# A change to a kernel

A Trainium2 kernel in raw Bass. Each change is traced through the code before it is run; then its result is given, and at the end why.

## The inputs

From the reference program:

~~~python
D_MODEL = 2048
BATCH = 1
SEQ = 256
DEPTH = 1
CTX_LEN = 256
GRID_W = 64
MLA_HEADS = 8
QK_NOPE_DIM = 128
QK_ROPE_DIM = 64
V_HEAD_DIM = 128
Q_LORA_RANK = 512
KV_LORA_RANK = 256
MLA_WIDTH = MLA_HEADS * V_HEAD_DIM
ATTN_SCALE = (QK_NOPE_DIM + QK_ROPE_DIM) ** -0.5
ROPE_BASE = 10000.0
Q_BLOCK = 128
CONV_WIDTH = D_MODEL - MLA_WIDTH
CONV_K = 3
Q_END = Q_LORA_RANK
KV_END = Q_END + KV_LORA_RANK
KR_END = KV_END + QK_ROPE_DIM
IN_COLS = KR_END + 3 * CONV_WIDTH
N_EXPERTS = 32
N_EXPERT_GROUPS = 4
TOPK_GROUPS = 2
TOP_K = 4
EXPERT_FF = 256
SHARED_FF = 512
ROUTED_SCALE = 2.5
N_MOD = 6
NORM_EPS = 1e-6
kernel_name = "hybrid_mla_shortconv_moe_dit_block"
_drawn_inputs = setup_inputs
def setup_inputs(seed: int = 0) -> dict:
    key = jax.random.key(seed)
    ks = jax.random.split(key, 26)
    f32 = jnp.float32
    def nrm(k, shape, s):
        return jax.random.normal(k, shape, f32) * s
    def gain(k, shape):
        return 1.0 + 0.02 * jax.random.normal(k, shape, f32)
    d = D_MODEL
    return {
        "x": nrm(ks[0], (BATCH, SEQ, d), 1.0),
        "c": nrm(ks[1], (BATCH, d), 1.0),
        "ctx": nrm(ks[2], (BATCH, CTX_LEN, d), 1.0),
        "c_ctx": nrm(ks[3], (d,), 1.0),
        "w_mod": nrm(ks[4], (DEPTH, d, N_MOD * d), 0.5 * d ** -0.5),
        "b_mod": nrm(ks[5], (DEPTH, N_MOD * d), 0.02),
        "attn_norm": gain(ks[6], (DEPTH, d)),
        "w_in": nrm(ks[7], (DEPTH, d, IN_COLS), d ** -0.5),
        "q_a_norm": gain(ks[8], (DEPTH, Q_LORA_RANK)),
        "w_q_b": nrm(ks[9], (DEPTH, Q_LORA_RANK, MLA_HEADS * (QK_NOPE_DIM + QK_ROPE_DIM)), Q_LORA_RANK ** -0.5),
        "kv_a_norm": gain(ks[10], (DEPTH, KV_LORA_RANK)),
        "w_kv_b": nrm(ks[11], (DEPTH, KV_LORA_RANK, MLA_HEADS * (QK_NOPE_DIM + V_HEAD_DIM)), KV_LORA_RANK ** -0.5),
        "conv_w": nrm(ks[12], (DEPTH, CONV_K, CONV_WIDTH), CONV_K ** -0.5),
        "o_norm_mla": gain(ks[13], (DEPTH, MLA_WIDTH)),
        "o_norm_conv": gain(ks[14], (DEPTH, CONV_WIDTH)),
        "w_out": nrm(ks[15], (DEPTH, d, d), d ** -0.5),
        "ffn_norm": gain(ks[16], (DEPTH, d)),
        "w_router": nrm(ks[17], (DEPTH, d, N_EXPERTS), d ** -0.5),
        "router_bias": nrm(ks[18], (DEPTH, N_EXPERTS), 0.01),
        "w_exp_gate": nrm(ks[19], (DEPTH, N_EXPERTS, d, EXPERT_FF), d ** -0.5),
        "w_exp_up": nrm(ks[20], (DEPTH, N_EXPERTS, d, EXPERT_FF), d ** -0.5),
        "w_exp_down": nrm(ks[21], (DEPTH, N_EXPERTS, EXPERT_FF, d), EXPERT_FF ** -0.5),
        "w_sh_gate": nrm(ks[22], (DEPTH, d, SHARED_FF), d ** -0.5),
        "w_sh_up": nrm(ks[23], (DEPTH, d, SHARED_FF), d ** -0.5),
        "w_sh_down": nrm(ks[24], (DEPTH, SHARED_FF, d), SHARED_FF ** -0.5),
        "final_norm": gain(ks[25], (d,)),
    }
def setup_inputs(seed=0):
    import zlib
    import numpy as np
    out = dict(_drawn_inputs(seed))
    spreads = {}
    factors = {'attn_norm': 3.251,
     'q_a_norm': 7.341,
     'o_norm_mla': 3.425,
     'o_norm_conv': 3.056,
     'final_norm': 2.717}
    for name, (base, spread) in spreads.items():
        noise = np.random.default_rng([zlib.crc32(name.encode()), seed]).standard_normal(out[name].shape)
        drawn = base * np.exp(spread * noise) if base else spread * noise
        out[name] = __import__('jax').numpy.asarray(drawn.astype(out[name].dtype))
    for name, factor in factors.items():
        out[name] = (out[name] * factor).astype(out[name].dtype)
    return out
~~~

## The kernel

This version passes the check below. Parts that the changes do not touch are left out, as marked.

~~~python
from contextlib import ExitStack
import numpy as np
import concourse.bass as bass
from concourse import mybir
from concourse.alu_op_type import AluOpType as ALU
ACT = mybir.ActivationFunctionType
AX = mybir.AxisListType
F32 = mybir.dt.float32
BF16 = mybir.dt.bfloat16
I32 = mybir.dt.int32
P = 128
D = 2048
T = 256
KC = D // P
HEADS, NOPE, ROPE, VD = 8, 128, 64, 128
QL, KVL = 512, 256
CW = D - HEADS * VD
KR0 = QL + KVL
CONV0 = KR0 + ROPE
NE, NG, FF = 32, 4, 256
EPS = 1e-6
SCALE = float(NOPE + ROPE) ** -0.5
GRID_W = 64
ROUTED_SCALE = 2.5
TOP_K = 4
SLOTS = 64
PASSES = T // SLOTS
BIG = 1e30
C_ID, C_ONE, C_ROTQ, C_DUP, C_ROTK = 0, 128, 256, 384, 512
C_COS, C_SIN, C_SEL2, C_SUM4, C_TRI, C_IOTA, C_LOW, C_HALF = 640, 896, 1152, 1160, 1192, 1320, 1384, 1400
NCONST = 1401
V_AN, V_QN, V_KN, V_CW, V_OM, V_OC, V_FN = 0, 16, 20, 22, 46, 54, 62
NVEC = 78
# ... lines 34 to 61 left out
def block_kernel(nc, x, c, ctx_in, c_ctx, w_mod, b_mod, attn_norm, w_in, q_a_norm, w_q_b, kv_a_norm, w_kv_b,
                 conv_w, o_norm_mla, o_norm_conv, w_out, ffn_norm, w_router, router_bias,
                 w_exp_gate, w_exp_up, w_exp_down, w_sh_gate, w_sh_up, w_sh_down, final_norm, consts, out):
    with ExitStack() as stack:
        def sb(name, shape, dt=F32):
            return stack.enter_context(nc.sbuf_tensor(name, shape, dt))
        def sem(name):
            return stack.enter_context(nc.semaphore(name))
# ... lines 70 to 81 left out
        conv = sb("conv", [P, 1540])
# ... lines 83 to 107 left out
        mslot = [ring[:, 3 * 4096 + 2048 * s:3 * 4096 + 2048 * (s + 1)].rearrange("p (k n) -> p k n", k=4)
                 for s in range(4)]
# ... lines 110 to 130 left out
        nT = nreg[:, :].rearrange("p (c t) -> p c t", c=KC)
        prob = [nreg[:, 0:512], nreg[:, 512:1024], nreg[:, 7680:8192]]
        pT = nreg[:, 1024:3072].rearrange("p (b k q) -> p b k q", b=2, k=4)
        gaB = nreg[:, 3072:5120]
# ... lines 135 to 150 left out
        before, iota = cst[:, C_TRI:C_TRI + P], cst[:, C_IOTA:C_IOTA + SLOTS]
        low = cst[:, C_LOW:C_LOW + NG * NG].rearrange("p (a b) -> p a b", a=NG)
        ps = stack.enter_context(nc.psum_tensor("ps", [P, 8, 512], F32))
        BANKS_C, BANKS_H, BANKS_B = (1, 0), (2, 3), (4, 0)
        SCORE_BANK = (0, 1, 6)
        hsum = tiny[:, 140:148].rearrange("p (t n) -> p t n", t=2)
        finsum = tiny[:, 148:156].rearrange("p (t n) -> p t n", t=2)
        negmax, rowsum, rowmax, inverse = (tiny[:, 128:131], tiny[:, 131:134], tiny[:, 134:137], tiny[:, 137:140])
        small_in, x_in, ctx_ld, wkr_in, router_in, gain_in = (sem("small_in"), sem("x_in"), sem("ctx_ld"), sem("wkr_in"),
                                                     sem("router_in"), sem("gain_in"))
# ... lines 161 to 164 left out
        zeroed, silu_c, small_T, small_done = sem("zeroed"), sem("silu_c"), sem("small_T"), sem("small_done")
        mod_rows, part_full, mod_cols, modT_done = (sem("mod_rows"), sem("part_full"), sem("mod_cols"),
                                                    sem("modT_done"))
        ctxs_ready = sem("ctxs_ready")
        xT_lat, xT_ctx = sem("xT_lat"), sem("xT_ctx")
        squares, xs_ready, amul_ready, xT_full, nT_lat, nT_ctx = (sem("squares"), sem("xs_ready"), sem("amul_ready"),
                                                                  sem("xT_full"), sem("nT_lat"), sem("nT_ctx"))
        q_full, q_out, q_sq = sem("q_full"), sem("q_out"), sem("q_sq")
        kv_full, kv_out, kv_sq = sem("kv_full"), sem("kv_out"), sem("kv_sq")
        kr_full, kr_sum, kr_mm, kr_done = (sem("kr_full"), sem("kr_sum"), sem("kr_mm"),
                                                   sem("kr_done"))
        stat_q, stat_kv, q_ready, kv_ready = (sem("stat_q"), sem("stat_kv"),
                                                        sem("q_ready"), sem("kv_ready"))
        conv_full, gc_out, u_out, y_out = sem("conv_full"), sem("gc_out"), sem("u_out"), sem("y_out")
        mods_ready, acc_done, bias_in = sem("mods_ready"), sem("acc_done"), sem("bias_in")
        proj_full, proj_act, proj_dve = sem("proj_full"), sem("proj_act"), sem("proj_dve")
        rot_full, qr_ready = sem("rot_full"), sem("qr_ready")
        csq, csq_used, msq, msq_used = sem("csq"), sem("csq_used"), sem("msq"), sem("msq_used")
        oc_ready, om_ready = sem("oc_ready"), sem("om_ready")
        score_full, neg_max, exp_done, p_ready = sem("score_full"), sem("neg_max"), sem("exp_done"), sem("p_ready")
        pT_full, pT_out, o_full, o_out = sem("pT_full"), sem("pT_out"), sem("o_full"), sem("o_out")
        wo_half, wo_full, h_part = sem("wo_half"), sem("wo_full"), sem("h_part")
        hsq, xh_ready, xh_act, hT_full, hT_act, hT_dve = (sem("hsq"), sem("xh_ready"), sem("xh_act"), sem("hT_full"), sem("hT_act"),
                                                  sem("hT_dve"))
        split_act, split_ready = sem("split_act"), sem("split_ready")
        rt_rows, rt_copied, rt_full, rt_sig, mask_ready, rank_full, rank_ready = (
            sem("rt_rows"), sem("rt_copied"), sem("rt_full"), sem("rt_sig"), sem("mask_ready"), sem("rank_full"),
            sem("rank_ready"))
        sh_gate, sh_up, sh_silu, sh_act, sh_down = (sem("sh_gate"), sem("sh_up"), sem("sh_silu"), sem("sh_act"),
                                                          sem("sh_down"))
        gu_in = [sem(f"gu_in{q}") for q in range(4)]
        gu_used = [sem(f"gu_used{q}") for q in range(4)]
        down_in = [sem(f"down_in{n}") for n in range(4)]
# ... lines 198 to 219 left out
        def k_of(s, k):
            return slot[s].rearrange("p (k n) -> p k n", k=k)
        FIRST = 0
        MOD_ORDER = [g for s in range(4) for g in (s, s + 4)]
        MOD_SLOTS = [(0, 1), (2, 5)]
        SETS = 4
        W_OUT = [(n, half) for n in range(4) for half in (1, 0)]
        USES = 7
        WO_USE = [((2, 0, 1)[j % 3], USES + j // 3 + 1) for j in range(len(W_OUT))]
        ATT_GROUP, OUT_GROUP = 16, 20
        SUM_AT = {5: 17, 9: 18, 13: 19}
        SH_SLOT = (0, 1, 2, 0, 4, 5)
        SH_USE = (11, 10, 11, 12, 1, 2)
        block = stack.enter_context(nc.Block())
        @block.sync
        def _(sp):
# ... lines 236 to 255 left out
            sp.dma_start(wkr[:, :, :], wi[:, :, KR0:CONV0]).then_inc(wkr_in, 16)
            def load_group(n, g, slots_, freed=None):
                for q in range(4):
                    if freed:
                        freed(n, q)
                    sp.dma_start(slots_[q], wm[:, 4 * q:4 * q + 4, bass.ds(g * 512, 512)]).then_inc(m_full[q], 16)
            def freed_by_pe(n, q):
                if q == 3:
                    sp.wait_ge(mod_rows, n)
                elif n != 2:
                    sp.wait_ge(m_used[q], n - 2)
            def freed_by_dve(n, q):
                sp.wait_ge(acc_done, 16 * (n - 9) + (4 * q + 4))
            sp.wait_ge(xT_full, KC)
            for n in range(2, 8):
                load_group(n, MOD_ORDER[n], mslot, freed_by_pe)
            def load_conv(i, s, col):
                sp.dma_start(k_of(s, KC), wi[:, :, bass.ds(col + i * 256, 256)]).then_inc(w_full[s], 16)
            load_group(8, 12, mslot, freed_by_pe)
            sp.wait_ge(q_full, 2)
            load_conv(0, 0, CONV0 + CW)
            sp.wait_ge(q_full, 4)
            load_conv(0, 1, CONV0 + 2 * CW)
            sp.wait_ge(kv_full, 2)
            load_conv(0, 2, CONV0)
            load_group(9, 13, mslot, freed_by_dve)
            with sp.Fori(1, 4) as i:
                sp.wait_ge(conv_full, 6 * i - 4)
                load_conv(i, 0, CONV0 + CW)
                load_group(2 * i + 8, 2 * i + 12, mslot, freed_by_dve)
                sp.wait_ge(conv_full, 6 * i - 2)
                load_conv(i, 1, CONV0 + 2 * CW)
                load_group(2 * i + 9, 2 * i + 13, mslot, freed_by_dve)
                sp.wait_ge(conv_full, 6 * i)
                load_conv(i, 2, CONV0)
            for s in range(2):
                sp.wait_ge(conv_full, 20 + 2 * s)
                sp.dma_start(slot[s][:, 0:3072].rearrange("p (k n) -> p k n", k=4), wq[:, :, 768 * s:768 * s + 768])\
                  .then_inc(w_full[s], 16)
            sp.wait_ge(conv_full, 24)
            sp.dma_start(k_of(2, 2), wkv).then_inc(w_full[2], 16)
            sp.dma_start(wr[:, :, :], w_router[0].rearrange("(c p) n -> p c n", p=P)).then_inc(router_in, 16)
            sp.dma_start(rb[:, :], router_bias.to_broadcast([P, NE])).then_inc(router_in, 16)
            def load_out(j):
                (n, half), (s, use) = W_OUT[j], WO_USE[j]
                if j >= 3:
                    sp.wait_ge(wo_full if j % 2 == 0 else wo_half, (j - 3) // 2 + 1)
                sp.dma_start(k_of(s, 8), wo[:, 8 * half:8 * half + 8, 512 * n:512 * n + 512]).then_inc(w_full[s], 16)
            sp.wait_ge(conv_full, 24)
            sp.dma_start(gaB, b_mod[:, 2 * D:3 * D].to_broadcast([P, D])).then_inc(bias_in, 16)
            sp.wait_ge(proj_full, 12)
            load_group(16, 8, aslot)
            sp.wait_ge(proj_full, 28)
            load_out(0)
            sp.dma_start(gfB, b_mod[:, 5 * D:6 * D].to_broadcast([P, D])).then_inc(bias_in, 16)
            for n in (17, 18, 19):
                load_group(n, n - 8, aslot, freed_by_dve)
            sp.wait_ge(acc_done, 16 * 12)
            load_out(1)
            load_out(2)
            sp.wait_ge(score_full, 2 * HEADS)
            sp.wait_ge(o_full, HEADS)
            load_group(20, 20, mslot)
            load_out(3)
            load_group(21, 21, mslot, freed_by_dve)
            load_out(4)
            load_out(5)
            load_group(22, 22, mslot, freed_by_dve)
            load_out(6)
            load_group(23, 23, mslot, freed_by_dve)
            load_out(7)
            sp.wait_ge(wo_full, 3)
# ... lines 328 to 337 left out
            def load_quarter(i, q):
                for u in range(2):
                    for g, src in ((0, wg), (1, wu)):
                        sp.dma_start(gu[:, q, u, g, :, :].rearrange("p k n -> p (k n)").rearrange("p (k n) -> p k n", k=4),
                                     src[:, bass.ds(2 * i + u, 1), 4 * q:4 * q + 4, :]
                                     .rearrange("p a c n -> p (a c) n")).then_inc(gu_in[q], 16)
            def load_down(i, n, u):
                sp.dma_start(down[u][:, :, 512 * n:512 * n + 512],
                             wd[:, bass.ds(2 * i + u, 1), :, 512 * n:512 * n + 512]
                             .rearrange("p a c n -> p (a c) n")).then_inc(down_in[n], 16)
# ... lines 348 to 384 left out
            def power(v):
                roots[0] += 1
                pool.wait_ge(mean_sq, roots[0])
                nc.gpsimd.tensor_tensor(v, v, cst[:, C_HALF:C_HALF + 1].to_broadcast(list(v.shape)), ALU.pow)\
                    .then_inc(root, 1)
# ... lines 390 to 398 left out
        def _(pe):
            def mm(o, l, r, start, stop):
                return nc.tensor.matmul(o, l, r, start=start, stop=stop)
# ... lines 402 to 406 left out
            def mod_cols_of(n, b, bank=5):
                pe.wait_ge(part_full, n + 1)
                if n is not FIRST:
                    pe.wait_ge(modT_done, n)
                for j in range(4):
                    ins = nc.tensor.transpose(ps[:, bank, 128 * j:128 * j + 128], part[:, b, 128 * j:128 * j + 128], ident)
                ins.then_inc(mod_cols, 1)
            def mod_sum(n):
                pe.wait_ge(acc_done, 16 * (n - 8) + 16)
                pe.wait_ge(modT_done, n)
            def mod_sum_cols(n, b):
                mod_sum(n)
                for j in range(4):
                    ins = mm(ps[:, 5, j:j + 1], part[:, b, 128 * j:128 * j + 128], ones[:, 0:1], True, True)
                ins.then_inc(mod_cols, 1)
            def mod_sum_wide(n):
                mod_sum(n)
                mm(ps[:, 5, :], ones, part[:, n % 2, :], True, True).then_inc(mod_cols, 1)
            def group_rows(n, slots_, bank):
                for k in range(KC):
                    q = k // 4
                    if k % 4 == 0:
                        pe.wait_ge(m_full[q], 16 * (n - 1))
                    ins = mm(ps[32 * (k % 4):32 * (k % 4) + 32, bank, :], csT[:, k, :], slots_[q][:, k % 4, :],
                             k < 4, k >= 12)
                    if k % 4 == 3:
                        ins.then_inc(m_used[q] if q < 3 else mod_rows, 1)
            def first_group(n):
                if n:
                    pe.wait_ge(modT_done, n)
                for k in range(KC):
                    half, q = k // 8, k % 4
                    s = MOD_SLOTS[n][half]
                    if k % 8 == 0:
                        pe.wait_ge(w_full[s], 16)
                    ins = mm(ps[32 * q:32 * q + 32, 7, :], csT[:, k, :], k_of(s, 8)[:, k % 8, :], k < 4, k >= 12)
                ins.then_inc(mod_rows, 1)
                mod_cols_of(FIRST if n == 0 else n, n, 7)
# ... lines 445 to 458 left out
            def query_set(s, ms):
                pe.wait_ge(nT_lat, 4 * s + 4)
                for m in ms:
                    w = k_of(m // 2, KC)
                    pe.wait_ge(w_full[m // 2], 16 * 2)
                    for k in range(4 * s, 4 * s + 4):
                        ins = mm(ps[:, m, 0:T], w[:, k, 128 * (m % 2):128 * (m % 2) + 128], nT[:, k, 0:T],
                                 k == 0, k == KC - 1)
                    if s == SETS - 1:
                        ins.then_inc(q_full, 1)
            def rotary_set(s):
                pe.wait_ge(wkr_in, 16)
                for k in range(4 * s, 4 * s + 4):
                    r = 64 * (k % 2)
                    ins = mm(ps[r:r + 64, 6, :], wkr[:, k, :], nT[:, k, :], k < 2, k >= 14)
                if s == SETS - 1:
                    ins.then_inc(kr_full, 1)
            def kv_set(s, m):
                pe.wait_ge(nT_ctx, 4 * s + 4)
                pe.wait_ge(w_full[2], 16 * 2)
                w = k_of(2, KC)
                for k in range(4 * s, 4 * s + 4):
                    ins = mm(ps[:, 4 + m, :], w[:, k, 128 * m:128 * m + 128], nT[:, k, :], k == 0, k == KC - 1)
                if s == SETS - 1:
                    ins.then_inc(kv_full, 1)
            def step_group(n):
                pe.wait_ge(modT_done, n)
                group_rows(n, mslot, 7)
            for s in range(SETS - 1):
                query_set(s, range(4) if s == 0 else (0, 1))
# ... lines 489 to 502 left out
            rotary_set(SETS - 1)
            pe.wait_ge(modT_done, 8)
            pe.wait_ge(q_sq, 4)
            for m in range(4):
# ... lines 507 to 512 left out
            kv_set(SETS - 1, 1)
            pe.wait_ge(kv_out, 1)
            pe.wait_ge(kv_sq, 2)
            for m in range(2):
                ins = mm(ps[:, 4, :], ones, squ[:, 1024 + 512 * m:1536 + 512 * m], m == 0, m == 1)
            ins.then_inc(stat_kv, 1)
            def conv_blocks(i, s, banks, ms=(0, 1)):
                pe.wait_ge(w_full[s], 16 * i + 16 * 3)
                w = k_of(s, KC)
                for m in ms:
                    for k in range(KC):
                        ins = mm(ps[:, banks[m], 0:T], w[:, k, 128 * m:128 * m + 128], nT[:, k, 0:T],
                                 k == 0, k == KC - 1)
                    ins.then_inc(conv_full, 1)
            with pe.Fori(0, 4) as i:
                conv_blocks(i, 0, BANKS_C, (0,))
                pe.wait_ge(modT_done, 2 * i + 8)
                conv_blocks(i, 0, BANKS_C, (1,))
                pe.wait_ge(kr_done, 1)
                conv_blocks(i, 1, BANKS_H)
                pe.wait_ge(kv_out, 2)
                mod_sum_cols(2 * i + 8, 0)
                pe.wait_ge(gc_out, 2 * i + 2)
                pe.wait_ge(mean_wide, 2)
                conv_blocks(i, 2, BANKS_B)
                mod_sum_cols(2 * i + 9, 1)
            pe.wait_ge(y_out, 8)
            def project(j, width, steps):
                if j >= 4:
                    pe.wait_ge(proj_dve if j % 2 else proj_act, (j - 4) // 2 + 1)
                for n, (ls, r) in enumerate(steps):
                    for u, l in enumerate(ls):
                        rows_ = slice(P // len(ls) * u, P // len(ls) * (u + 1))
                        ins = mm(ps[rows_, j % 4, 0:width], l, r, n == 0, n == len(steps) - 1)
                ins.then_inc(proj_full, 1)
            def rotate(p):
                pe.wait_ge(proj_act, 3 * (p // 2) + p % 2 + 1)
                if p >= 2:
                    pe.wait_ge(qr_ready, p - 1)
                mm(ps[:, 6 + p % 2, 0:T], cst[:, C_ROTQ:C_ROTQ + P], qraw[:, p % 2, :], True, True).then_inc(rot_full, 1)
# ... lines 553 to 563 left out
            def conv_square(k):
                pe.wait_ge(csq, k + 1)
                mm(ps[:, 5, 0:T], ones, sqr[:, k % 4, :], k == 0, k == 7).then_inc(csq_used, 1)
            pe.wait_ge(kv_ready, 1)
            pe.wait_ge(w_full[2], 16 * USES)
            pe.wait_ge(modT_done, 16)
            w = slot[2].rearrange("p (k h n) -> p k h n", k=2, h=HEADS)
            for h in range(HEADS):
                project(12 + h, 2 * T, [([w[:, k, h, 0:NOPE]], kvT[:, k, :]) for k in range(2)])
                if h >= 2:
# ... lines 574 to 585 left out
            def scores(n):
                h, t = n // 2, n % 2
                r = 64 * (h % 2)
                if n >= 3:
                    pe.wait_ge(exp_done, n - 2)
                bank = SCORE_BANK[n % 3]
                mm(ps[:, bank, :], qnT[:, h, 128 * t:128 * t + 128], knT[:, h, :], True, False)
                mm(ps[:, bank, :], qrT[r:r + 64, h // 2, 128 * t:128 * t + 128], krT[r:r + 64, :], False, True)\
                    .then_inc(score_full, 1)
            def head_square(h):
                pe.wait_ge(msq, h + 1)
                mm(ps[:, 7, 0:T], ones, sqr[:, h % 4, :], h == 0, h == 7).then_inc(msq_used, 1)
            scores(0)
            scores(1)
            scores(2)
            for n in range(2 * HEADS):
                h = n // 2
                pe.wait_ge(p_ready, n + 1)
                if n >= 2:
                    pe.wait_ge(pT_out, n - 1)
# ... lines 606 to 658 left out
            pe.wait_ge(rt_copied, 1)
            pe.wait_ge(modT_done, 24)
            for t in range(2):
                ins = mm(ps[:, 5, 32 * t:32 * t + 32], part[:, 0, 128 * t:128 * t + 128], sum4, True, True)
# ... lines 663 to 737 left out
                def scatter(n):
                    pe.wait_ge(ye_out, 4 * t + (n + 1))
                    for h in range(2):
                        m = 2 * n + h
                        pe.wait_ge(y_add, 8 * t + (16 + max(m - 1, 0)))
                        ins = mm(ps[:, 6 + h, :], pickT[:, 128 * h:128 * h + 128], ye[:, 512 * n:512 * n + 512], True, True)
                        if n < 3 and h == 0 and last:
                            ins.then_inc(down_used[n + 1], 1)
                    ins.then_inc(sc_full, 1)
# ... lines 747 to 766 left out
            def extra_passes(i):
                extra = pe.value_load(more[0:1, bass.ds(i, 1)], min_val=0, max_val=PASSES - 1)
                with pe.If(extra > 0):
                    with pe.Fori(0, extra):
                        pair_pass(i, pe.snap(passes, min_val=0, max_val=64), False)
                        pe.reg_add(passes, passes, 1)
# ... lines 773 to 779 left out
        def _(sc):
            def copy(o, i_):
                return nc.scalar.activation(o, i_, ACT.Copy)
# ... lines 783 to 792 left out
            def rows_out(n, bank, b, first):
                sc.wait_ge(mod_rows, n + 1)
                if not first:
                    sc.wait_ge(mod_cols, n - 1)
                copy(part[:, b, :], ps[:, bank, :]).then_inc(part_full, 1)
            sc.wait_ge(root, 1)
            for t in range(2):
                nc.scalar.activation(ctxs[:, t, :], ctxs[:, t, :], ACT.Identity, scale=tiny[:, 10 + t:11 + t])\
                    .then_inc(ctxs_ready, 1)
            rows_out(0, 7, 0, True)
# ... lines 803 to 807 left out
            for s in range(SETS):
# ... lines 809 to 812 left out
                for k in range(4 * s, 4 * s + 4):
                    nc.scalar.activation(nT[:, k, T:2 * T], nT[:, k, T:2 * T], ACT.Identity, bias=modT[:, k, 1:2],
                                         scale=amul[:, k, 1:2]).then_inc(nT_ctx, 1)
            for m in range(4):
                sc.wait_ge(q_full, m + 1)
# ... lines 818 to 820 left out
            def kv_square(m):
                sc.wait_ge(kv_full, m + 1)
                nc.scalar.activation(squ[:, 1024 + 512 * m:1536 + 512 * m], ps[:, 4 + m, :], ACT.Square).then_inc(kv_sq, 1)
            wide = [0]
            def square_root(v):
                wide[0] += 1
                sc.wait_ge(mean_wide, wide[0])
                nc.scalar.activation(v, v, ACT.Sqrt).then_inc(root_wide, 1)
            kv_square(0)
            square_root(rowq)
            kv_square(1)
            square_root(rowkv)
            with sc.Fori(0, 4) as i:
                for m in range(2):
                    sc.wait_ge(conv_full, 6 * i + m + 1)
                    copy(gcs[:, m, :], ps[:, BANKS_C[m], 0:T]).then_inc(gc_out, 1)
            for j in range(0, 28, 2):
                sc.wait_ge(proj_full, j + 1)
                bank = ps[:, j % 4, :]
                if j < 12:
                    s, n = j // 6, j % 6
                    if n == 4:
                        dst, src = qnT[:, 4 * s + 2, :], bank[:, 0:T]
                    else:
                        p = 2 * s + n // 2
                        if p >= 2:
# ... lines 847 to 862 left out
            def exponentials(n):
                sc.wait_ge(neg_max, n + 1)
                b = n % 3
                if n >= 3:
                    sc.wait_ge(pT_full, n - 2)
                nc.scalar.activation(prob[b], ps[:, SCORE_BANK[b], :], ACT.Exp, bias=negmax[:, b:b + 1],
                                     scale=SCALE, accum_out=rowsum[:, b:b + 1]).then_inc(exp_done, 1)
            def head_square(h):
                sc.wait_ge(o_out, h + 1)
                if h >= 4:
                    sc.wait_ge(msq_used, h - 3)
                nc.scalar.activation(sqr[:, h % 4, :], oT[:, h, :], ACT.Square).then_inc(msq, 1)
            sc.wait_ge(csq_used, 8)
            exponentials(0)
            exponentials(1)
            for n in range(2 * HEADS):
                h = n // 2
                if n + 2 < 2 * HEADS:
                    exponentials(n + 2)
                sc.wait_ge(pT_full, n + 1)
                if h >= 2:
                    sc.wait_ge(o_full, h - 1)
                copy(pT[:, h % 2, :, 128 * (n % 2):128 * (n % 2) + 128],
                     ps[:, 2 + n % 2, :].rearrange("p (k q) -> p k q", k=4)).then_inc(pT_out, 1)
                if n % 2 and h:
                    head_square(h - 1)
            head_square(HEADS - 1)
            square_root(rmla)
            for n in range(4):
                for t in range(2):
                    sc.wait_ge(h_part, 2 * n + t + 1)
                    if n:
# ... lines 895 to 899 left out
            for n in range(4):
                nc.scalar.activation(xh[:, 1, 512 * n:512 * n + 512], xres[:, 1, 512 * n:512 * n + 512], ACT.Identity,
                                     scale=stat[:, 11:12]).then_inc(xh_act, 1)
            for b in range(0, 8, 2):
                sc.wait_ge(hT_full, b + 1)
                for k in (2 * b, 2 * b + 1):
                    ins = nc.scalar.activation(hT[:, k, :], ps[:, b % 4, T * (k % 2):T * (k % 2) + T], ACT.Identity,
                                               bias=modT[:, 3 * KC + k, 0:1], scale=amul2[:, k:k + 1])
                ins.then_inc(hT_act, 1)
            sc.wait_ge(hT_full, 8)
# ... lines 910 to 921 left out
            def tokens_out(t, b):
                sc.wait_ge(gx_full, 4 * t + (b + 1))
                for j in range(4):
                    k = 4 * b + j
                    ins = nc.scalar.activation(xg[:, k, :], ps[:, b % 2, 128 * j:128 * j + 128], ACT.Identity,
                                               bias=modT[:, 3 * KC + k, 0:1], scale=amul2[:, k:k + 1])
                ins.then_inc(gx_act, 1)
            def pair_pass(t, ahead=True):
# ... lines 930 to 944 left out
            def final_squares(n):
                for t in range(2):
                    m = 2 * n + t
                    sc.wait_ge(fin_h, m + 1)
                    if m >= 4:
                        sc.wait_ge(fin_sq, m - 3)
                    nc.scalar.activation(nreg[:, 512 * (m % 4):512 * (m % 4) + 512], xres[:, t, 512 * n:512 * n + 512],
                                         ACT.Square, accum_out=finsum[:, t, n:n + 1]).then_inc(fin_sq, 1)
# ... lines 953 to 957 left out
            def extra_passes(i):
                extra = sc.value_load(more[0:1, bass.ds(i, 1)], min_val=0, max_val=PASSES - 1)
                with sc.If(extra > 0):
                    with sc.Fori(0, extra):
                        pair_pass(sc.snap(passes, min_val=0, max_val=64))
                        sc.reg_add(passes, passes, 1)
# ... lines 964 to 972 left out
            for n in range(4):
                sc.wait_ge(fin_gain, n + 1)
                nc.scalar.activation(xres[:, 1, 512 * n:512 * n + 512], yacc[:, 1, 512 * n:512 * n + 512], ACT.Identity,
                                     scale=stat[:, 15:16]).then_inc(fin_act, 1)
        @block.vector
        def _(ve):
            V = nc.vector
            steps = [0]
            def link(ins):
                steps[0] += 1
                ins.then_inc(v_step, 1)
                ve.wait_ge(v_step, steps[0])
            roots = [0]
            wide = [0]
            def mean_square_wide(o, i_, n):
                V.tensor_scalar(o, i_, 1.0 / n, EPS, ALU.mult, ALU.add).then_inc(mean_wide, 1)
                wide[0] += 1
            def root_inverse_wide(o):
                ve.wait_ge(root_wide, wide[0])
                link(V.reciprocal(o, o))
            def rsqrt_wide(o, i_, n):
                mean_square_wide(o, i_, n)
                root_inverse_wide(o)
            def rsqrt(o, i_, n):
                V.tensor_scalar(o, i_, 1.0 / n, EPS, ALU.mult, ALU.add).then_inc(mean_sq, 1)
                roots[0] += 1
                ve.wait_ge(root, roots[0])
# ... lines 1000 to 1006 left out
            def cols_out(n, g, bank=5):
                ve.wait_ge(mod_cols, n + 1)
                V.tensor_reduce(modT[:, bass.ds(4 * g, 4), :],
                                ps[:, bank, :].rearrange("p (c q r) -> p c r q", c=4, q=4)[:, :, 0:2, :], AX.X, ALU.add)\
                    .then_inc(modT_done, 1)
            def accumulate(n, b, slots_=mslot, quarters=range(4)):
                acc = part[:, b, :]
                for q in quarters:
                    if q == 0:
                        ve.wait_ge(mod_cols, n - 1)
                    ve.wait_ge(m_full[q], 16 * (n - 1))
                    for k in range(4):
                        w, scale = slots_[q][:, k, :], csT[:, 4 * q + k, 0:1]
                        if q == k == 0:
                            ins = V.tensor_scalar(acc, w, scale, None, ALU.mult)
                        else:
                            ve.wait_ge(acc_done, 16 * (n - 8) + (4 * q + k))
                            ins = V.scalar_tensor_tensor(out=acc, in0=w, scalar=scale, in1=acc, op0=ALU.mult,
                                                         op1=ALU.add)
                        ins.then_inc(acc_done, 1)
            def sum_out(n, g):
                ve.wait_ge(mod_cols, n + 1)
                V.tensor_copy(modT[:, bass.ds(4 * g, 4), 0:1], ps[:, 5, 0:4].unsqueeze(2)).then_inc(modT_done, 1)
            def gate_out(n):
                gate, m = (gaB, n - ATT_GROUP) if n < OUT_GROUP else (gfB, n - OUT_GROUP)
                chunk = gate[:, 512 * m:512 * m + 512]
                ve.wait_ge(bias_in, 32)
                ve.wait_ge(mod_cols, n + 1)
                V.tensor_tensor(chunk, chunk, ps[:, 5, :], ALU.add).then_inc(modT_done, 1)
            ve.wait_ge(squares, 4)
            rsqrt(tiny[:, 8:12], stat[:, 0:4], D)
            for t in range(2):
                V.tensor_scalar(xs[:, t, :], xres[:, t, :], tiny[:, 8 + t:9 + t], None, ALU.mult).then_inc(xs_ready, 1)
            cols_out(0, MOD_ORDER[0], 7)
            for k in range(KC):
# ... lines 1042 to 1045 left out
            for s in range(SETS):
                if s:
                    for n in (2 * s, 2 * s + 1):
                        cols_out(n, MOD_ORDER[n], 7)
                ve.wait_ge(modT_done, 2 * s + 2)
                for at in (4 * s, 4 * (s + 4)):
                    ins = V.tensor_tensor(modT[:, at:at + 4, :], modT[:, at:at + 4, :],
# ... lines 1053 to 1061 left out
            for m in range(4):
                ve.wait_ge(q_sq, m + 1)
                V.tensor_scalar(qaT[:, m, :], ps[:, m, 0:T], vecT[:, V_QN + m:V_QN + m + 1], None, ALU.mult)\
                    .then_inc(q_out, 1)
            def kv_gain(m):
                ve.wait_ge(kv_sq, m + 1)
                V.tensor_scalar(kvT[:, m, :], ps[:, 4 + m, :], vecT[:, V_KN + m:V_KN + m + 1], None, ALU.mult)\
                    .then_inc(kv_out, 1)
            kv_gain(0)
            ve.wait_ge(stat_q, 1)
# ... lines 1072 to 1082 left out
            ins.then_inc(q_ready, 1)
            ve.wait_ge(stat_kv, 1)
            rsqrt_wide(rowkv, ps[:, 4, :], KVL)
            ve.wait_ge(kv_out, 2)
            for m in range(2):
                ins = V.tensor_tensor(kvT[:, m, :], kvT[:, m, :], rowkv, ALU.mult)
            ins.then_inc(kv_ready, 1)
            base, LINKS = steps[0], 3
            with ve.Fori(0, 4) as i:
                def tap(j, m):
                    return vecT[:, bass.ds(V_CW + 8 * j + m + 2 * i, 1)]
                accumulate(2 * i + 8, 0)
                for m in range(2):
                    ve.wait_ge(conv_full, 6 * i + 3 + m)
                    ve.wait_ge(gc_out, 2 * i + m + 1)
                    V.tensor_tensor(upad[:, m, 1:T + 1], ps[:, 2 + m, 0:T], gcs[:, m, :], ALU.mult).then_inc(u_out, 1)
                ve.wait_ge(u_out, 2 * i + 2)
                for m in range(2):
                    ins = V.tensor_scalar(ycv[:, m, :], upad[:, m, 1:T + 1], tap(1, m), None, ALU.mult)
                ins.then_inc(v_step, 1)
                ve.wait_ge(v_step, 3 * i + base + 1)
                for j in (0, 2):
                    for m in range(2):
                        ins = V.scalar_tensor_tensor(out=ycv[:, m, :], in0=upad[:, m, j:j + T], scalar=tap(j, m),
                                                     in1=ycv[:, m, :], op0=ALU.mult, op1=ALU.add)
                    ins.then_inc(v_step, 1)
                    ve.wait_ge(v_step, 3 * i + base + 2 + j // 2)
                sum_out(2 * i + 8, 2 * i + 12)
                accumulate(2 * i + 9, 1)
                for m in range(2):
                    ve.wait_ge(conv_full, 6 * i + 5 + m)
                    V.tensor_tensor(oT[:, bass.ds(8 + m + 2 * i, 1), :].rearrange("p a t -> p (a t)"), ps[:, BANKS_B[m], 0:T],
                                    ycv[:, m, :], ALU.mult).then_inc(y_out, 1)
                sum_out(2 * i + 9, 2 * i + 13)
            steps[0] += 4 * LINKS
            ve.wait_ge(modT_done, 16)
            link(V.tensor_tensor(modT[:, 48:80, 0:1], modT[:, 48:80, 0:1], bT[:, 48:80].unsqueeze(2), ALU.add))
            V.scalar_tensor_tensor(out=amul2[:, :].rearrange("p (c a) -> p c a", a=1), in0=modT[:, 64:80, 0:1], scalar=1.0,
                                   in1=vecT[:, V_FN:V_FN + KC].rearrange("p (c a) -> p c a", a=1),
                                   op0=ALU.add, op1=ALU.mult).then_inc(mods_ready, 1)
            def rope(p):
                ve.wait_ge(rot_full, p + 1)
                ve.wait_ge(proj_act, 3 * (p // 2) + p % 2 + 1)
                link(V.tensor_tensor(ycv[:, p % 2, :], ps[:, 6 + p % 2, 0:T], sinT, ALU.mult))
                link(V.tensor_tensor(qrT[:, p, :], qraw[:, p % 2, :], cosT, ALU.mult))
                V.tensor_tensor(qrT[:, p, :], qrT[:, p, :], ycv[:, p % 2, :], ALU.add).then_inc(qr_ready, 1)
            for j in range(1, 28, 2):
# ... lines 1130 to 1141 left out
                if j in (17, 19, 21, 23):
                    accumulate(ATT_GROUP, 0, aslot, ((j - 17) // 2,))
                if j == 25:
                    ve.wait_ge(csq_used, 8)
                    mean_square_wide(rconv, ps[:, 5, 0:T], CW)
            root_inverse_wide(rconv)
            for k in range(8):
                V.scalar_tensor_tensor(out=oT[:, 8 + k, :], in0=oT[:, 8 + k, :], scalar=vecT[:, V_OC + k:V_OC + k + 1],
                                       in1=rconv, op0=ALU.mult, op1=ALU.mult).then_inc(oc_ready, 1)
            def maximum(n):
                ve.wait_ge(score_full, n + 1)
                b = n % 3
                link(V.tensor_reduce(rowmax[:, b:b + 1], ps[:, SCORE_BANK[b], :], AX.X, ALU.max))
                V.tensor_scalar(negmax[:, b:b + 1], rowmax[:, b:b + 1], -SCALE, None, ALU.mult).then_inc(neg_max, 1)
            def head_out(h):
                ve.wait_ge(o_full, h + 1)
                V.tensor_copy(oT[:, h, :], ps[:, 4, 0:T]).then_inc(o_out, 1)
            maximum(0)
            maximum(1)
            for n in range(2 * HEADS):
                b = n % 3
                ve.wait_ge(exp_done, n + 1)
                if n >= 3:
                    ve.wait_ge(p_ready, n - 2)
                link(V.reciprocal(inverse[:, b:b + 1], rowsum[:, b:b + 1]))
                V.tensor_scalar(prob[b], prob[b], inverse[:, b:b + 1], None, ALU.mult).then_inc(p_ready, 1)
                if n + 2 < 2 * HEADS:
                    maximum(n + 2)
                if n % 2 and n > 1:
                    head_out(n // 2 - 1)
                if n == 1:
                    gate_out(ATT_GROUP)
                elif n - 1 in SUM_AT:
                    gate_out(SUM_AT[n - 1])
                if n < 12:
                    accumulate(ATT_GROUP + 1 + n // 4, (n // 4 + 1) % 2, aslot, (n % 4,))
            head_out(HEADS - 1)
            ve.wait_ge(msq_used, 8)
            rsqrt_wide(rmla, ps[:, 7, 0:T], HEADS * VD)
            for k in range(8):
                V.scalar_tensor_tensor(out=oT[:, k, :], in0=oT[:, k, :], scalar=vecT[:, V_OM + k:V_OM + k + 1],
                                       in1=rmla, op0=ALU.mult, op1=ALU.mult).then_inc(om_ready, 1)
            ve.wait_ge(modT_done, OUT_GROUP)
            for n in range(4):
                accumulate(OUT_GROUP + n, n % 2)
                ve.wait_ge(wo_full, n + 1)
                for t in range(2):
# ... lines 1189 to 1200 left out
            for n in range(4):
                V.tensor_scalar(xh[:, 0, 512 * n:512 * n + 512], xres[:, 0, 512 * n:512 * n + 512], stat[:, 10:11], None,
                                ALU.mult).then_inc(xh_ready, 1)
            gate_out(OUT_GROUP + 3)
# ... lines 1205 to 1229 left out
            gm = tiny[:, 104:112]
            link(V.tensor_scalar(gm, tiny[:, 104:112], 1.5, None, ALU.is_lt))
            link(V.tensor_tensor(sel[:, :, :].rearrange("p t (g e) -> p t g e", g=NG),
                                 sel[:, :, :].rearrange("p t (g e) -> p t g e", g=NG),
# ... lines 1234 to 1264 left out
            def shared_act(u):
                for m in range(2):
                    n = 2 * u + m
                    ve.wait_ge(sh_up, n + 1)
                    ve.wait_ge(sh_silu, n + 1)
                    if u:
                        ve.wait_ge(sh_down, 8)
                    V.tensor_tensor(shT[:, m, :], ps[:, 2 + m, 0:T], shS[:, m, :], ALU.mult).then_inc(sh_act, 1)
            def shared_out(u):
                for j in range(8):
                    t, m = j // 4, j % 4
                    ve.wait_ge(sh_down, 8 * u + j + 1)
                    y = yacc[:, t, 512 * m:512 * m + 512]
                    if u == 0:
                        V.tensor_copy(y, ps[:, 4 + m, :]).then_inc(y_add, 1)
                    else:
                        ve.wait_ge(y_add, j + 1)
                        V.tensor_tensor(y, y, ps[:, 4 + m, :], ALU.add).then_inc(y_add, 1)
# ... lines 1283 to 1308 left out
            def picks(i, n):
                for j in range(2):
                    for u in range(2):
                        ins = V.tensor_scalar(pick[:, j, 64 * u:64 * u + 64], iota,
                                              slots[:, bass.ds(n * (2 * NE) + j * NE + 2 * i + u, 1)], None, ALU.is_equal)
                ins.then_inc(pick_ready, 1)
            def weighted_picks(i, n):
                for j in range(2):
                    for u in range(2):
                        ins = V.tensor_scalar(pickw[:, j, 64 * u:64 * u + 64], iota,
                                              slots[:, bass.ds(n * (2 * NE) + j * NE + 2 * i + u, 1)],
                                              weights[:, bass.ds(j * NE + 2 * i + u, 1)], ALU.is_equal, ALU.mult)
                ins.then_inc(pickw_ready, 1)
            def tokens_out(t, b):
                ve.wait_ge(gx_full, 4 * t + (b + 1))
                for j in range(4):
                    k = 4 * b + j
                    ins = V.tensor_scalar(xg[:, k, :], ps[:, b % 2, 128 * j:128 * j + 128], amul2[:, k:k + 1],
                                          modT[:, 3 * KC + k, 0:1], ALU.mult, ALU.add)
                ins.then_inc(gx_dve, 1)
# ... lines 1329 to 1356 left out
            def extra_of(i):
                return ve.value_load(more[0:1, bass.ds(i, 1)], min_val=0, max_val=PASSES - 1)
# ... lines 1359 to 1366 left out
            def extra_passes(i):
                extra = extra_of(i)
                with ve.If(extra > 0):
                    ve.reg_mov(left, extra)
                    with ve.Fori(0, extra):
                        ve.reg_add(left, left, -1)
                        pair_pass(ve.snap(passes, min_val=0, max_val=64), (i, ve.snap(left, min_val=0, max_val=PASSES - 2)))
                        ve.reg_add(passes, passes, 1)
# ... lines 1375 to 1378 left out
            extra_passes(NE // 2 - 1)
            ve.wait_ge(modT_done, 24)
            pair_pass(ve.snap(passes, min_val=0, max_val=64), None)
            ve.wait_ge(fin_sq, 8)
# ... lines 1383 to 1389 left out
_INS = ["x", "c", "ctx", "c_ctx", "w_mod", "b_mod", "attn_norm", "w_in", "q_a_norm", "w_q_b", "kv_a_norm", "w_kv_b",
        "conv_w", "o_norm_mla", "o_norm_conv", "w_out", "ffn_norm", "w_router", "router_bias",
        "w_exp_gate", "w_exp_up", "w_exp_down", "w_sh_gate", "w_sh_up", "w_sh_down", "final_norm"]
def kernel(**inputs):
    import concourse.bacc as _bacc
    from concourse.bass_utils import run_bass_kernel_spmd as _run
    nc = _bacc.Bacc("TRN2", target_bir_lowering=False, num_devices=1)
    arrays = {f"in_{name}": np.ascontiguousarray(inputs[name]) for name in _INS}
    arrays["in_consts"] = constants()
    args = [nc.dram_tensor(name, a.shape, F32, kind="ExternalInput").ap() for name, a in arrays.items()]
    args.append(nc.dram_tensor("out", (1, T, D), F32, kind="ExternalOutput").ap())
    block_kernel(nc, *args)
    r = _run(nc, [arrays], core_ids=[0])
    return r.results[0]["out"]
~~~

## The check

Each version is built for the chip and then run in the instruction-level simulator with its race detector on. The run must end, and the outputs must be finite and agree with the reference within bounds. A version can fail by a data race, a semaphore race, a deadlock, NaN or inf, wrong values, a read of memory that it has not written, or a refusal by the build. The simulator fills memory that was never written with NaN and refuses most reads of bytes that still belong to an earlier tile.

## Change 1, to the kernel above

~~~diff
--- before.py
+++ after.py
@@ -182,6 +182,7 @@
         csq, csq_used, msq, msq_used = sem("csq"), sem("csq_used"), sem("msq"), sem("msq_used")
         oc_ready, om_ready = sem("oc_ready"), sem("om_ready")
         score_full, neg_max, exp_done, p_ready = sem("score_full"), sem("neg_max"), sem("exp_done"), sem("p_ready")
+        inv_ready = sem("inv_ready")
         pT_full, pT_out, o_full, o_out = sem("pT_full"), sem("pT_out"), sem("o_full"), sem("o_out")
         wo_half, wo_full, h_part = sem("wo_half"), sem("wo_full"), sem("h_part")
         hsq, xh_ready, xh_act, hT_full, hT_act, hT_dve = (sem("hsq"), sem("xh_ready"), sem("xh_act"), sem("hT_full"), sem("hT_act"),
@@ -285,9 +286,9 @@
                 load_group(2 * i + 8, 2 * i + 12, mslot, freed_by_dve)
                 sp.wait_ge(conv_full, 6 * i - 2)
                 load_conv(i, 1, CONV0 + 2 * CW)
-                load_group(2 * i + 9, 2 * i + 13, mslot, freed_by_dve)
                 sp.wait_ge(conv_full, 6 * i)
                 load_conv(i, 2, CONV0)
+                load_group(2 * i + 9, 2 * i + 13, mslot, freed_by_dve)
             for s in range(2):
                 sp.wait_ge(conv_full, 20 + 2 * s)
                 sp.dma_start(slot[s][:, 0:3072].rearrange("p (k n) -> p k n", k=4), wq[:, :, 768 * s:768 * s + 768])\
@@ -528,14 +529,14 @@
                 conv_blocks(i, 0, BANKS_C, (0,))
                 pe.wait_ge(modT_done, 2 * i + 8)
                 conv_blocks(i, 0, BANKS_C, (1,))
+                pe.wait_ge(kv_out, 2)
+                mod_sum_cols(2 * i + 8, 0)
                 pe.wait_ge(kr_done, 1)
                 conv_blocks(i, 1, BANKS_H)
-                pe.wait_ge(kv_out, 2)
-                mod_sum_cols(2 * i + 8, 0)
+                mod_sum_cols(2 * i + 9, 1)
                 pe.wait_ge(gc_out, 2 * i + 2)
                 pe.wait_ge(mean_wide, 2)
                 conv_blocks(i, 2, BANKS_B)
-                mod_sum_cols(2 * i + 9, 1)
             pe.wait_ge(y_out, 8)
             def project(j, width, steps):
                 if j >= 4:
@@ -873,12 +874,19 @@
                     sc.wait_ge(msq_used, h - 3)
                 nc.scalar.activation(sqr[:, h % 4, :], oT[:, h, :], ACT.Square).then_inc(msq, 1)
             sc.wait_ge(csq_used, 8)
+            def scale(n):
+                b = n % 3
+                sc.wait_ge(inv_ready, n + 1)
+                nc.scalar.activation(prob[b], prob[b], ACT.Identity, scale=inverse[:, b:b + 1]).then_inc(p_ready, 1)
             exponentials(0)
             exponentials(1)
+            scale(0)
             for n in range(2 * HEADS):
                 h = n // 2
                 if n + 2 < 2 * HEADS:
                     exponentials(n + 2)
+                if n + 1 < 2 * HEADS:
+                    scale(n + 1)
                 sc.wait_ge(pT_full, n + 1)
                 if h >= 2:
                     sc.wait_ge(o_full, h - 1)
@@ -1092,6 +1100,8 @@
                 def tap(j, m):
                     return vecT[:, bass.ds(V_CW + 8 * j + m + 2 * i, 1)]
                 accumulate(2 * i + 8, 0)
+                accumulate(2 * i + 9, 1)
+                sum_out(2 * i + 8, 2 * i + 12)
                 for m in range(2):
                     ve.wait_ge(conv_full, 6 * i + 3 + m)
                     ve.wait_ge(gc_out, 2 * i + m + 1)
@@ -1107,8 +1117,6 @@
                                                      in1=ycv[:, m, :], op0=ALU.mult, op1=ALU.add)
                     ins.then_inc(v_step, 1)
                     ve.wait_ge(v_step, 3 * i + base + 2 + j // 2)
-                sum_out(2 * i + 8, 2 * i + 12)
-                accumulate(2 * i + 9, 1)
                 for m in range(2):
                     ve.wait_ge(conv_full, 6 * i + 5 + m)
                     V.tensor_tensor(oT[:, bass.ds(8 + m + 2 * i, 1), :].rearrange("p a t -> p (a t)"), ps[:, BANKS_B[m], 0:T],
@@ -1156,15 +1164,18 @@
             def head_out(h):
                 ve.wait_ge(o_full, h + 1)
                 V.tensor_copy(oT[:, h, :], ps[:, 4, 0:T]).then_inc(o_out, 1)
-            maximum(0)
-            maximum(1)
-            for n in range(2 * HEADS):
+            def invert(n):
                 b = n % 3
                 ve.wait_ge(exp_done, n + 1)
                 if n >= 3:
                     ve.wait_ge(p_ready, n - 2)
-                link(V.reciprocal(inverse[:, b:b + 1], rowsum[:, b:b + 1]))
-                V.tensor_scalar(prob[b], prob[b], inverse[:, b:b + 1], None, ALU.mult).then_inc(p_ready, 1)
+                V.reciprocal(inverse[:, b:b + 1], rowsum[:, b:b + 1]).then_inc(inv_ready, 1)
+            maximum(0)
+            maximum(1)
+            invert(0)
+            for n in range(2 * HEADS):
+                if n + 1 < 2 * HEADS:
+                    invert(n + 1)
                 if n + 2 < 2 * HEADS:
                     maximum(n + 2)
                 if n % 2 and n > 1:
~~~

### Trace

1. Hunks in order.
 - (a) New semaphore `inv_ready`.
 - (b) SP: in `Fori(1, 4)`, `load_group(2 * i + 9, ...)` moves after `load_conv(i, 2, CONV0)`; touches `mslot`, `m_full`, `slot[2]`.
 - (c) PE conv loop: `mod_sum_cols(2 * i + 8, 0)` with its `kv_out` wait moves before `conv_blocks(i, 1, BANKS_H)`; `mod_sum_cols(2 * i + 9, 1)` moves before `conv_blocks(i, 2, BANKS_B)`; touches bank 5, `mod_cols`.
 - (d) ACT attention: new `scale(n)` multiplies `prob[b]` by `inverse[:, b]` and increments `p_ready`.
 - (e) DVE conv loop: `accumulate(2 * i + 9, 1)` and `sum_out(2 * i + 8, ...)` move to the front, before the `upad` products; touches `part`, `modT`, `acc_done`, `modT_done`.
 - (f) DVE attention: `invert(n)` keeps the reciprocal and increments `inv_ready`; the DVE multiply is gone.

2. Hunk (b), does SP stall? At i=1 SP waits `conv_full` 2, loads (1,0), then group 10 with `freed_by_dve`: `acc_done` 20, 24, 28, 32, which is `accumulate(9)`. Group 9 is loaded before the loop, so this arrives. It then waits `conv_full` 4 and 6, loads (1,2), and loads group 11 at `acc_done` 36 to 48, which is `accumulate(10)`. `conv_full` 6 needs PE past `mod_sum(9)`, which needs `acc_done` 32 and `modT_done` 9; neither needs group 11. At i=2, `conv_full` 12 needs `mod_sum(11)`, so `acc_done` 64 from `accumulate(11)`, whose group was loaded in the previous trip. At i=3, `conv_full` 18 needs `accumulate(13)`, loaded at i=2. No cycle.

3. Can PE and DVE deadlock at i=0? DVE runs `accumulate(8, 0)` (`mod_cols` 7, `m_full` 112), then `accumulate(9, 1)` (`mod_cols` 8, `m_full` 128), then `sum_out(8)` waits `mod_cols` 9. PE supplies it after `conv_blocks(0, 0, ...)`, `modT_done` 8 and `acc_done` 16, all available. PE then waits `modT_done` 9 in `mod_sum(9)`, given by that `sum_out(8)`. `sum_out(9)` waits `mod_cols` 10. At i=3 the numbers are 14 and 15, with `acc_done` 112 and 128 and `modT_done` 14 and 15; same shape.

4. Bank 5 and `part`. `mod_sum_cols(9, 1)` overwrites columns 0:4 of bank 5 after `modT_done` 9, so `sum_out(8)` has read them. `mod_sum_cols(10, 0)` waits `modT_done` 10. The first use of bank 5 follows kv block 1, covered by `kv_out` 2 and by the earlier `kv_sq` 2 wait. `accumulate(10, 0)` rewrites `part` half 0 after `mod_cols` 9, the read by group 8; `accumulate(11, 1)` waits `mod_cols` 10. These are ordered.

5. Which orders did the moved pieces supply besides their own? In the old loop the closing `mod_sum_cols(9, 1)` waited `modT_done` 9, and `sum_out(8)` on DVE came after the `upad` products and taps. So PE could not begin trip 1 before DVE had read `gcs` of trip 0. Now `sum_out(8)` precedes the products. Question: what else orders the next write of `gcs` after that read?

6. The writer is ACT: `sc.wait_ge(conv_full, 6 * i + m + 1)` then `copy(gcs[:, m, :], ps[:, BANKS_C[m], 0:T])`. At i=1, m=0 it waits `conv_full` 7, and it is the only wait there. The reader is DVE at i=0, m=0: `V.tensor_tensor(upad[:, m, 1:T + 1], ps[:, 2 + m, 0:T], gcs[:, m, :], ALU.mult)` after `conv_full` 3 and `gc_out` 1.
 Tracing `conv_full` 7 back: it is `conv_blocks(1, 0, BANKS_C, (0,))`, which waits only `w_full[0]` 64. PE before it passed `mod_sum(9)` (`acc_done` 32, `modT_done` 9), `gc_out` 2 (ACT), `mean_wide` 2 (before the loop) and `conv_blocks(0, 2, BANKS_B)`, which waits `w_full[2]` 48. None of those comes after the DVE product: `acc_done` 32 and `modT_done` 9 are both posted before it in DVE's stream.
 The weights: `load_conv(1, 0, ...)` on SP waits `conv_full` 2, and SP before that went through group 9's `acc_done` 4 to 16. Again before the product. `gcs` has only the two `m` slices and no trip parity in its index.

7. So nothing orders ACT's overwrite of `gcs[:, 0, :]` in trip 1 after DVE's read in trip 0. In typical timing DVE reads soon after `sum_out(8)` while PE still does 32 matmuls, so the values may survive, but the order is missing. For m=1 the path differs: `pe.wait_ge(modT_done, 2 * i + 8)` is 10 at i=1, from `sum_out(9)` issued after the products, before `conv_blocks(i, 0, BANKS_C, (1,))`. Only slice 0 is exposed.
 At i=2 the copy waits `conv_full` 13. `load_conv(2, 0, ...)` follows group 11's `acc_done` 48, which is `accumulate(10)`, ahead of trip 1's product; PE's `mod_sum(11)` wants `acc_done` 64 and `modT_done` 11, also ahead. The same gap recurs at trips 2 and 3.

8. Banks after the move. Bank 1 is rewritten in trip 1 after `gc_out` 2, so ACT's read is done. Banks 2, 3 and 4 and the second half of the C pair, bank 0, are rewritten only after `modT_done` 10, posted by DVE after the products and the `oT` multiplies. `upad` and `ycv` stay within DVE. The PSUM side is not exposed by the move.

9. Attention, hang check. DVE: `maximum(0)`, `maximum(1)`, `invert(0)`, then `invert(1)` on `exp_done` 2, then `maximum(2)`. ACT: `exponentials(0)`, `exponentials(1)`, `scale(0)` on `inv_ready` 1, then `exponentials(2)` on `neg_max` 3, `scale(1)` on `inv_ready` 2. A middle trip n=3: `invert(4)` needs `exp_done` 5 from ACT's n=2 and `p_ready` 2; `exponentials(4)` needs `neg_max` 5 (DVE n=2) and `pT_full` 2. `head_out(0)` then needs `o_full` 1, which rests on earlier `pT_out`. Last: `invert(15)` at n=14 needs `exp_done` 16, ACT's n=13. No cycle in the printed lines.

10. Attention, memory. `scale(n)` reads `prob[b]` after `inv_ready` n+1, and `invert(n)` had waited `exp_done` n+1, so the exponential has landed. `invert(3)` rewrites `inverse[:, 0]` after `p_ready` 1, `scale(0)`'s read. `exponentials(3)` rewrites `rowsum[:, 0]` behind ACT's earlier `inv_ready` 1 wait, and `prob[0]` behind `pT_full` 1. An ACTIVATE may take its scale as a per-partition pointer operand, as the Trainium skill's page "ScalarE: Activation LUTs" states. `p_ready` and `inv_ready` each have one incrementing engine.

11. Weighing. The attention split closes, and so do the counts and banks of the conv loop. What remains is the lost write-after-read order on `gcs[:, 0, :]`, met at conv trip 1, between ACT's copy and DVE's product. The Trainium skill's architecture page says engines run in parallel unless a semaphore stands between them, and here none does. The left-out lines sit outside the conv loops of PE and DVE and the printed ACT loop. The forecast is a data race; wrong values would need the copy actually to overtake the read.

Verdict before the run: it fails with a data race (chance of passing: 7 in 100).

### Result

The version failed with a data race.

~~~text
RaceCondition: Single-core race (core 0)
WRITE(conv) without proper synchronization with prior op READ(conv) which is DVE instruction #113, but this WRITE is only synchronized with DVE instructions through #112.
Prior Instruction I-3879 : DVE TensorTensor wait:S[gc_out]>=R[DVE_tmp_3792] out=[dt.float32@conv_set+513:[[1540, 128], [1, 256]]] in=[dt.float32@ps_set+1024:[[4096, 128], [1, 256]], dt.float32@conv_set:[[1540, 128], [1, 256]]] op=AluOpType.mult  update:S[u_out]++1
Current Instruction I-3058 : ACT Activation wait:S[conv_full]>=R[Activation_tmp_3055] out=[dt.float32@conv_set:[[1540, 128], [1, 256]]] in=[dt.float32@ps_set+512:[[4096, 128], [1, 256]], 0, 1, 0] func=ActivationFunctionType.Copy  update:S[gc_out]++1
~~~

## Trying a fix

Step 7 found this fault. I-3058 is ACT's copy into `gcs[:, 0, :]` (`conv_set`, offset 0); I-3879, DVE #113, reads that slice and posts `u_out`, while ACT is synchronized only through #112. ACT needs the previous trip's products, `u_out` at 2 * i.

~~~diff
--- before.py
+++ after.py
@@ -833,4 +833,5 @@
             square_root(rowkv)
             with sc.Fori(0, 4) as i:
+                sc.wait_ge(u_out, 2 * i)
                 for m in range(2):
                     sc.wait_ge(conv_full, 6 * i + m + 1)
~~~

Each DVE product posts one `u_out`, so 2 * i covers both reads of every earlier trip, and slice 1 as well. At trip 0 the wait is for zero. Later increments need this trip's `gc_out`, hence follow the wait. DVE's earlier products need only earlier copies and `conv_full` counts, so no cycle appears. The remaining risk is a hidden fault in the attention split, whose printed orders close. Chance of passing: 88 in 100.

The patched version passed the check.

The run confirms the lost order as the fault; the patched version was not run on a chip. The patch cures it and keeps both parts of the change. It orders slightly more than the fault needs: from trip 1 on, slice 0 needs `u_out` 2 * i - 1, yet also waits for the m=1 product. PE's `modT_done` wait, moved ahead of the trip's first block, would also serve by the printed waits; that version was not run. "need only earlier copies" is false: DVE also waits `mod_cols`, `m_full` and `acc_done` beforehand. None of these waits for the copies that the new wait holds back, so there is still no cycle.

## Why change 1 failed

A single buffer that another engine reads may be overwritten in the next trip only behind a wait, direct or through other engines, that cannot be met before its last read is done. The rule comes from the message and the Trainium skill's architecture page: engines run in parallel unless a semaphore orders them. Before the change, PE's closing waits were met only after the products. On a chip the overwrite is possible, though PE still has 52 matmuls to run first; whether values would be damaged was not tested.

The trace in hindsight. The cause was reached. Steps 5 and 6 decided it: they asked what else orders the `gcs` overwrite and traced it back to posts that come before the product. Step 7 is false in "PE still does 32 matmuls": after PE's `modT_done` 9 wait come 4 in `mod_sum_cols(9, 1)`, 32 in `conv_blocks(0, 2, BANKS_B)` and 16 in `conv_blocks(1, 0, BANKS_C, (0,))`, which makes 52. The patched version keeps the moved groups and the split attention and ends cleanly, which agrees with the no-deadlock findings of steps 2, 3 and 9. No second fault showed. No deciding step rested on left-out lines.

To carry over. When a semaphore-posting instruction moves ahead of other work on its engine, list what that post used to vouch for, and for each buffer read by the work left behind, find a wait that still orders the next overwrite of those bytes after the read.
